# A change to a kernel

A Trainium2 kernel in raw Bass. Each change is traced through the code before it is run; then its result is given, and at the end why.

## The reference

~~~python
import math
import jax, jax.numpy as jnp
from jax import lax
import numpy as np
D_MODEL = 1024
BATCH = 1
SEQ = 4096
DEPTH = 1
CHUNK = 64
D_MIX = D_MODEL
SB_HEADS = 8
SB_HEAD_DIM = 64
SB_WIDTH = SB_HEADS * SB_HEAD_DIM
LRU_WIDTH = D_MIX - SB_WIDTH
LRU_BLOCKS = 8
LRU_BLOCK_W = LRU_WIDTH // LRU_BLOCKS
CONV_W = 4
RG_C = 8.0
Q_BLOCK = 128
N_GROUPS = 4
EXPERTS_PER_GROUP = 8
N_EXPERTS = N_GROUPS * EXPERTS_PER_GROUP
TOP_K_FINE = 2
D_EXPERT = 512
EPS = 1e-6
IN_COLS = 3 * SB_WIDTH + 2 * LRU_WIDTH
kernel_name = "hymba_stickbreak_rglru_hiermoe"
def _rms(x, g):
    xf = x.astype(jnp.float32)
    y = xf * lax.rsqrt(jnp.mean(xf * xf, axis=-1, keepdims=True) + EPS)
    return (y * g.astype(jnp.float32)).astype(x.dtype)
def _stick_breaking(q, k, v):
    b, h, s, d = q.shape
    nb = s // Q_BLOCK
    scale = 1.0 / math.sqrt(d)
    qb = q.reshape(b, h, nb, Q_BLOCK, d).transpose(2, 0, 1, 3, 4)
    key_pos = jnp.arange(s)
    def one_block(args):
        q_blk, blk = args
        t_pos = blk * Q_BLOCK + jnp.arange(Q_BLOCK)
        mask = key_pos[None, :] < t_pos[:, None]
        z = jnp.einsum('bhqd,bhkd->bhqk', q_blk, k).astype(jnp.float32) * scale
        log_nb_raw = jax.nn.log_sigmoid(-z)
        log_b = z + log_nb_raw
        log_nb = jnp.where(mask, log_nb_raw, 0.0)
        excl = lax.cumsum(log_nb, axis=3, reverse=True) - log_nb
        a = jnp.where(mask, jnp.exp(log_b + excl), 0.0)
        return jnp.einsum('bhqk,bhkd->bhqd', a.astype(v.dtype), v)
    out = lax.map(one_block, (qb, jnp.arange(nb)))
    return out.transpose(1, 0, 3, 2, 4).reshape(b, s, h * d)
def _causal_dwconv(x, w, bias):
    c = x.shape[-1]
    y = lax.conv_general_dilated(
        x, w.reshape(CONV_W, 1, c).astype(x.dtype), window_strides=(1,),
        padding=[(CONV_W - 1, 0)], dimension_numbers=('NWC', 'WIO', 'NWC'),
        feature_group_count=c)
    return y + bias
def _rglru(xc, w_rgate, b_rgate, w_igate, b_igate, lam):
    b, s, c = xc.shape
    xb = xc.reshape(b, s, LRU_BLOCKS, LRU_BLOCK_W)
    r = jax.nn.sigmoid(jnp.einsum('bsnc,ncd->bsnd', xb, w_rgate).reshape(b, s, c) + b_rgate)
    i = jax.nn.sigmoid(jnp.einsum('bsnc,ncd->bsnd', xb, w_igate).reshape(b, s, c) + b_igate)
    log_a = RG_C * r.astype(jnp.float32) * jax.nn.log_sigmoid(lam.astype(jnp.float32))
    a = jnp.exp(log_a)
    mult = jnp.sqrt(-jnp.expm1(2.0 * log_a))
    u = mult * (i * xc).astype(jnp.float32)
    def combine(left, right):
        a1, b1 = left
        a2, b2 = right
        return a1 * a2, a2 * b1 + b2
    _, hseq = lax.associative_scan(combine, (a, u), axis=1)
    return hseq.astype(xc.dtype)
def _hier_moe(u, w_group, b_group, w_fine, b_fine, w_e_gate, w_e_up, w_e_down):
    b, s, d = u.shape
    n = b * s
    xt = u.reshape(n, d)
    g_logits = (xt @ w_group + b_group).astype(jnp.float32)
    g_probs = jax.nn.softmax(g_logits, axis=-1)
    g_idx = jnp.argmax(g_probs, axis=-1)
    g_p = jnp.take_along_axis(g_probs, g_idx[:, None], axis=-1)
    f_logits = (xt @ w_fine + b_fine).astype(jnp.float32).reshape(n, N_GROUPS, EXPERTS_PER_GROUP)
    f_logits = jnp.take_along_axis(f_logits, g_idx[:, None, None], axis=1)[:, 0]
    f_probs = jax.nn.softmax(f_logits, axis=-1)
    top_p, top_i = lax.top_k(f_probs, TOP_K_FINE)
    top_p = top_p / jnp.sum(top_p, axis=-1, keepdims=True)
    weights = (g_p * top_p).reshape(-1)
    expert_ids = (g_idx[:, None] * EXPERTS_PER_GROUP + top_i).reshape(-1).astype(jnp.int32)
    order = jnp.argsort(expert_ids)
    tok = order // TOP_K_FINE
    xs = xt[tok]
    sizes = jnp.bincount(expert_ids, length=N_EXPERTS).astype(jnp.int32)
    hg = lax.ragged_dot(xs, w_e_gate, sizes)
    hu = lax.ragged_dot(xs, w_e_up, sizes)
    ys = lax.ragged_dot(jax.nn.silu(hg) * hu, w_e_down, sizes)
    ys = ys * weights[order][:, None].astype(ys.dtype)
    out = jnp.zeros((n, d), ys.dtype).at[tok].add(ys)
    return out.reshape(b, s, d).astype(u.dtype)
def setup_inputs(seed: int = 0) -> dict:
    key = jax.random.key(seed)
    ks = jax.random.split(key, 24)
    f32 = jnp.float32
    nrm = lambda k, shp, fan: jax.random.normal(k, shp, f32) * (fan ** -0.5)
    u_dec = jax.random.uniform(ks[10], (LRU_WIDTH,), f32, 0.9, 0.999)
    a0 = u_dec ** (1.0 / RG_C)
    lam = jnp.log(a0) - jnp.log1p(-a0)
    return {
        "x": jax.random.normal(ks[0], (BATCH, SEQ, D_MODEL), f32),
        "norm1_g": 1.0 + 0.05 * jax.random.normal(ks[1], (D_MODEL,), f32),
        "w_in": nrm(ks[2], (D_MODEL, IN_COLS), D_MODEL),
        "conv_w": nrm(ks[3], (CONV_W, LRU_WIDTH), CONV_W),
        "conv_b": 0.02 * jax.random.normal(ks[4], (LRU_WIDTH,), f32),
        "w_rgate": nrm(ks[5], (LRU_BLOCKS, LRU_BLOCK_W, LRU_BLOCK_W), LRU_BLOCK_W),
        "b_rgate": 0.02 * jax.random.normal(ks[6], (LRU_WIDTH,), f32),
        "w_igate": nrm(ks[7], (LRU_BLOCKS, LRU_BLOCK_W, LRU_BLOCK_W), LRU_BLOCK_W),
        "b_igate": 0.02 * jax.random.normal(ks[8], (LRU_WIDTH,), f32),
        "lam": lam,
        "sb_norm_g": 1.0 + 0.05 * jax.random.normal(ks[9], (SB_WIDTH,), f32),
        "lru_norm_g": 1.0 + 0.05 * jax.random.normal(ks[11], (LRU_WIDTH,), f32),
        "w_out": nrm(ks[12], (D_MIX, D_MODEL), D_MIX),
        "norm2_g": 1.0 + 0.05 * jax.random.normal(ks[13], (D_MODEL,), f32),
        "w_group": nrm(ks[14], (D_MODEL, N_GROUPS), D_MODEL),
        "b_group": 0.01 * jax.random.normal(ks[15], (N_GROUPS,), f32),
        "w_fine": nrm(ks[16], (D_MODEL, N_EXPERTS), D_MODEL),
        "b_fine": 0.01 * jax.random.normal(ks[17], (N_EXPERTS,), f32),
        "w_e_gate": nrm(ks[18], (N_EXPERTS, D_MODEL, D_EXPERT), D_MODEL),
        "w_e_up": nrm(ks[19], (N_EXPERTS, D_MODEL, D_EXPERT), D_MODEL),
        "w_e_down": nrm(ks[20], (N_EXPERTS, D_EXPERT, D_MODEL), D_EXPERT),
        "final_g": 1.0 + 0.05 * jax.random.normal(ks[21], (D_MODEL,), f32),
    }
def reference(x, norm1_g, w_in, conv_w, conv_b, w_rgate, b_rgate, w_igate, b_igate, lam,
              sb_norm_g, lru_norm_g, w_out, norm2_g, w_group, b_group, w_fine, b_fine,
              w_e_gate, w_e_up, w_e_down, final_g):
    b, s, _ = x.shape
    h = x
    for _layer in range(DEPTH):
        u = _rms(h, norm1_g)
        proj = u @ w_in
        q, k, v, x_lru, g_lru = jnp.split(
            proj, [SB_WIDTH, 2 * SB_WIDTH, 3 * SB_WIDTH, 3 * SB_WIDTH + LRU_WIDTH], axis=-1)
        to_heads = lambda t: t.reshape(b, s, SB_HEADS, SB_HEAD_DIM).transpose(0, 2, 1, 3)
        out_sb = _stick_breaking(to_heads(q), to_heads(k), to_heads(v))
        xc = _causal_dwconv(x_lru, conv_w, conv_b)
        out_lru = _rglru(xc, w_rgate, b_rgate, w_igate, b_igate, lam) * jax.nn.gelu(g_lru, approximate=True)
        mixed = jnp.concatenate([_rms(out_sb, sb_norm_g), _rms(out_lru, lru_norm_g)], axis=-1)
        h = h + mixed @ w_out
        h = h + _hier_moe(_rms(h, norm2_g), w_group, b_group, w_fine, b_fine,
                          w_e_gate, w_e_up, w_e_down)
    return _rms(h, final_g)
_drawn_inputs = setup_inputs
def setup_inputs(seed=0):
    import zlib
    import numpy as np
    out = dict(_drawn_inputs(seed))
    spreads = {}
    factors = {'b_rgate': 6.326, 'b_igate': 5.089, 'b_group': 58.7, 'b_fine': 5.428}
    for name, (base, spread) in spreads.items():
        noise = np.random.default_rng([zlib.crc32(name.encode()), seed]).standard_normal(out[name].shape)
        drawn = base * np.exp(spread * noise) if base else spread * noise
        out[name] = __import__('jax').numpy.asarray(drawn.astype(out[name].dtype))
    for name, factor in factors.items():
        out[name] = (out[name] * factor).astype(out[name].dtype)
    return out
~~~

## The kernel

This version passes the check below. Parts that the changes do not touch are left out, as marked.

~~~python
from contextlib import ExitStack
import numpy as np
import concourse.bass as bass
from concourse import mybir
F32 = mybir.dt.float32
F32R = mybir.dt.float32r
BF16 = mybir.dt.bfloat16
I32 = mybir.dt.int32
U32 = mybir.dt.uint32
ALU = mybir.AluOpType
ACT = mybir.ActivationFunctionType
AX = mybir.AxisListType
P = 128
D = 1024
S = 4096
DC = D // P
GT = 512
NG = S // GT
TT = GT // P
NT = S // P
HD = 64
# ... lines 22 to 28 left out
NGRP = 4
EPG = 8
NE = NGRP * EPG
DE = 512
FC = DE // P
TOPK = 2
MAX_TILES = S * TOPK // P + NE
WIDE = MAX_TILES + 2
MATRICES = 3
WM = D * DE // P
LEAD = 2
PIECES = 4
MASKED = -1e30
VALID, LATER = S, 2 * S
def alloc(nc, ctx):
    held = []
    def sem(name):
        held.append(nc.alloc_semaphore(name))
        return held[-1]
# ... lines 48 to 52 left out
    sb = lambda name, shape, dt=F32: ctx.enter_context(nc.sbuf_tensor(name, shape, dt))
    ps = lambda name, shape, dt=F32: ctx.enter_context(nc.psum_tensor(name, shape, dt))
    return sb, ps, sem
# ... lines 56 to 60 left out
def constants(nc, k, io):
    with ExitStack() as ctx:
        sb, ps, sem = alloc(nc, ctx)
        filled, selected, loaded = sem("c_filled"), sem("c_selected"), sem("c_loaded")
        block = ctx.enter_context(nc.Block())
        @block.gpsimd
# ... lines 67 to 73 stand in the diff
            nc.gpsimd.memset(k.mask[:], 0.0).then_inc(filled, 1)
            pool.wait_ge(filled, 1)
# ... lines 76 to 82 stand in the diff
            pool.wait_ge(selected, 1)
        @block.sync
        def _(sp):
# ... lines 86 to 92 left out
            for dst, src in ((k.b_router[:, 0:NGRP], io.b_group), (k.b_router[:, NGRP:], io.b_fine)):
                sp.dma_start(dst, src.unsqueeze(0).partition_broadcast(P)).then_inc(loaded, 16)
# ... lines 95 to 100 left out
class NormedGroups:
    def __init__(self, nc, k, io, sb, ps, sem, tag, normed=False):
        self.nc, self.k, self.io, self.normed = nc, k, io, normed
        self.x = sb(tag + "x", [P, TT, D])
        self.junk = sb(tag + "junk", [P, D])
# ... lines 106 to 111 left out
        self.squared = sem(tag + "squared")
# ... lines 113 to 118 left out
    def load(self, sp, G):
        for t in range(TT):
            sp.dma_start(self.x[:, t, :], self.io.x[bass.ds(G * GT + t * P, P), :]).then_inc(self.x_loaded[t], 16)
# ... lines 122 to 124 left out
    def norm(self, act, G):
        nc = self.nc
        for t in range(TT):
# ... lines 128 to 130 left out
            nc.scalar.activation(self.junk[:], self.x[:, t, :], ACT.Square,
                                 accum_out=self.sumsq[:, t:t + 1]).then_inc(self.squared, 1)
# ... lines 133 to 135 left out
    def scale(self, dve, G):
# ... lines 137 to 155 left out
    def high(self, act, G, chunks=range(DC)):
        nc = self.nc
        for c in chunks:
            act.wait_ge(self.transposed, G * DC + c + 1)
            nc.scalar.activation(self.hi[:, c, :], self.tr[c % 2][:], ACT.Copy,
                                 scale=self.k.g_norm1[:, c:c + 1]).then_inc(self.hi_ready, 1)
    def low(self, dve, G, chunks=range(DC)):
        nc = self.nc
        for c in chunks:
            dve.wait_ge(self.hi_ready, G * DC + c + 1)
            nc.vector.scalar_tensor_tensor(self.lo[:, c, :], self.tr[c % 2][:], self.k.g_norm1[:, c:c + 1],
                                           f32(self.hi[:, c, :]), ALU.mult, ALU.subtract).then_inc(self.lo_ready, 1)
# ... lines 168 to 187 left out
    def __init__(self, nc, src, cols, sb, sem, tag, gain=None):
# ... lines 189 to 195 left out
    def load(self, sp):
        for c in range(DC):
            if c >= 2:
                sp.wait_ge(self.low_ready, c - 1)
            sp.dma_start(self.raw[:, c % 2, :], self.src[c * P:(c + 1) * P, :]).then_inc(self.arrived[c % 2], 16)
    def factor(self, c):
        return 1.0 if self.gain is None else self.gain[:, c:c + 1]
    def high(self, act, chunks=range(DC)):
        for c in chunks:
            act.wait_ge(self.arrived[c % 2], 16 * (c // 2 + 1))
            self.nc.scalar.activation(self.hi[:, c, :], self.raw[:, c % 2, :], ACT.Copy,
                                      scale=self.factor(c)).then_inc(self.high_ready, 1)
    def low(self, dve, chunks=range(DC)):
        for c in chunks:
            dve.wait_ge(self.high_ready, c + 1)
            self.nc.vector.scalar_tensor_tensor(self.lo[:, c, :], self.raw[:, c % 2, :], self.factor(c),
                                                f32(self.hi[:, c, :]), ALU.mult, ALU.subtract).then_inc(self.low_ready, 1)
# ... lines 213 to 222 left out
        sb, ps, sem = alloc(nc, outer)
        weights = SplitWeights(nc, io.w_in[:, 0:3 * W_SB], 3 * W_SB, sb, sem, "qkv_")
# ... lines 225 to 363 left out
        sb, ps, sem = alloc(nc, outer)
        weights = SplitWeights(nc, io.w_in[:, 3 * W_SB:], 2 * W_LRU, sb, sem, "lru_")
# ... lines 366 to 536 left out
                def link(instruction):
                    count[0] += 1
                    instruction.then_inc(step, 1)
                    dve.wait_ge(step, count[0])
# ... lines 541 to 598 left out
def attention(nc, k, io):
# ... lines 600 to 603 left out
    scale = HD ** -0.5
    with ExitStack() as ctx:
        sb, ps, sem = alloc(nc, ctx)
# ... lines 607 to 727 left out
        def sigmoids(act, hp, step):
# ... lines 729 to 733 left out
            done = nc.scalar.activation(pair(stay[:, step % 4, :]), pair(z[step % 2][:]), ACT.Sigmoid, scale=-scale)
            done.then_inc(stay_ready, 1)
        def turned(act, hp, step):
            G, c, s = unit_of(step)
            first = query_start(c, G, s) // P
# ... lines 739 to 743 left out
        def results(act, hp, step):
# ... lines 745 to 750 left out
            for qt in range(TT):
                cols = slice(qt * P, (qt + 1) * P)
                done = nc.scalar.activation(stage[:, bank_of(G), cols], out[bank_of(G)][:, cols], ACT.Identity,
# ... lines 754 to 803 left out
def mix(nc, k, io):
    with ExitStack() as outer:
        sb, ps, sem = alloc(nc, outer)
        weights = SplitWeights(nc, io.w_out, D, sb, sem, "mix_", gain=k.g_mix)
        with ExitStack() as ctx:
            sb, ps, sem = alloc(nc, ctx)
            RING = 4
            NR = NGRP + NE
# ... lines 812 to 818 left out
            x = sb("mix_x", [P, RING, D])
# ... lines 820 to 826 stand in the diff
            sums = ps("mix_sums", [P, 2])
            tr = [ps(f"mix_tr{i}", [P, GT]) for i in range(2)]
            logits = ps("mix_logits", [P, NR])
            params = sem("mix_params")
            raw_loaded = [sem(f"mix_raw_loaded{i}") for i in range(RING)]
            x_loaded = [sem(f"mix_x_loaded{i}") for i in range(RING)]
# ... lines 833 to 843 left out
            squared = sem("mix_squared")
# ... lines 845 to 850 left out
            logits_ready = sem("mix_logits_ready")
# ... lines 852 to 858 left out
            def load(sp, G, t):
                T = G * RING + t
                sp.dma_start(raw[:, t, :, :], io.mix_t[:, bass.ds(T * P, P)].rearrange("(c p) s -> p c s", p=P)
                             ).then_inc(raw_loaded[t], 16)
                sp.dma_start(x[:, t, :], io.x[bass.ds(T * P, P), :]).then_inc(x_loaded[t], 16)
# ... lines 864 to 873 left out
            def _(sp):
                for s in stored:
                    sp.sem_inc(s, 32)
                sp.dma_start(g_norm2[:], io.norm2_g.unsqueeze(0).partition_broadcast(P)).then_inc(params, 16)
                with nc.allow_non_contiguous_dma(reason="router weights, once"):
                    sp.dma_start(w_router[:, :, 0:NGRP], io.w_group.rearrange("(c p) n -> p c n", p=P)).then_inc(params, 16)
                    sp.dma_start(w_router[:, :, NGRP:], io.w_fine.rearrange("(c p) n -> p c n", p=P)).then_inc(params, 16)
                load(sp, 0, 0)
                weights.load(sp)
                for t in range(1, RING):
                    load(sp, 0, t)
# ... lines 885 to 890 stand in the diff
                    pool.wait_ge(sq_ready, T + 1)
                    pool.wait_ge(sums_done, T + 1)
                    pairs = sq[:, t % 2, :, :].rearrange("p (c two) s -> p c two s", two=2)
# ... lines 894 to 899 stand in the diff
                pe.wait_ge(u2_t_ready, T + 1)
                for c in range(DC):
                    last = nc.tensor.transpose(tr[c // 4][:, (c % 4) * P:(c % 4 + 1) * P], u2[:, t, c * P:(c + 1) * P],
                                               k.ident[:])
                last.then_inc(u2_transposed, 1)
            def pe_logits(pe, T, t):
                pe.wait_ge(u2_t_ready, T + 2)
                pe.wait_ge(logits_ready, T + 1)
# ... lines 908 to 911 left out
            def pe_group(pe, G, first, last):
                for t in range(RING):
                    T = G * RING + t
                    before = not (first and t == 0)
# ... lines 916 to 958 left out
            def act_group(act, G, first, last):
                for t in range(RING):
# ... lines 961 to 963 left out
                    nc.scalar.activation(rms[:], sums[:], ACT.Sqrt, scale=1.0 / W_SB, bias=k.eps[:]).then_inc(rms_ready, 1)
# ... lines 965 to 968 left out
                    if not (first and t == 0):
                        act_u2_t(act, T - 1, (t - 1) % RING)
# ... lines 971 to 977 stand in the diff
            @block.scalar
            def _(act):
# ... lines 980 to 982 left out
                act_u2_t(act, NT - 1, RING - 1)
            def dve_low(dve, G, t):
# ... lines 985 to 993 stand in the diff
                    dve.wait_ge(rms_ready, T + 2)
# ... lines 995 to 999 left out
                    for n in range(2):
                        cols = slice(n * GT, (n + 1) * GT)
                        dve.wait_ge(first_done, T * 2 + n + 1)
                        nc.vector.scalar_tensor_tensor(h[:, t, cols], half_out[0][n][:], rinv[:, 0:1], x[:, t, cols],
                                                       ALU.mult, ALU.add).then_inc(half_ready, 1)
# ... lines 1005 to 1008 left out
                    for n in range(2):
                        cols = slice(n * GT, (n + 1) * GT)
                        dve.wait_ge(second_done, T * 2 + n + 1 + 2 * RING)
                        dve.wait_ge(half_ready, T * 2 + n + 3)
# ... lines 1013 to 1025 stand in the diff
                                 (half_ready, 2), (h_ready, 2), (squared, 1), (rms2_ready, 1), (rinv2_ready, 1),
# ... lines 1027 to 1036 stand in the diff
        self.src = [io.w_e_gate, io.w_e_up, io.w_e_down]
        self.chunks = [DC, DC, FC]
        self.raw = sb("ew_raw", [P, MATRICES, WM])
        self.hi = sb("ew_hi", [P, MATRICES, WM], F32R)
        self.lo = sb("ew_lo", [P, MATRICES, WM], F32R)
        self.loaded = [sem(f"ew_loaded{m}") for m in range(MATRICES)]
        self.high_ready = [sem(f"ew_high_ready{m}") for m in range(MATRICES)]
        self.low_ready = [sem(f"ew_low_ready{m}") for m in range(MATRICES)]
    def load(self, sp, e):
        for m in range(MATRICES):
            if not isinstance(e, int):
                hold(sp, self.k, self.low_ready[m], e * PIECES)
            elif e > 0:
                sp.wait_ge(self.low_ready[m], e * PIECES)
            one = self.src[m][bass.ds(e, 1)].rearrange("e (c p) n -> p (e c) n", p=P)
            sp.dma_start(self.raw[:, m, :].rearrange("p (c n) -> p c n", c=self.chunks[m]), one).then_inc(self.loaded[m], 16)
    def high(self, act, m, e):
        act.wait_ge(self.loaded[m], e * 16 + 16)
        for i in range(PIECES):
            cols = slice(i * WM // PIECES, (i + 1) * WM // PIECES)
            self.nc.scalar.activation(self.hi[:, m, cols], self.raw[:, m, cols], ACT.Copy).then_inc(self.high_ready[m], 1)
    def low(self, engine, m, e, pieces=range(PIECES)):
        for i in pieces:
            cols = slice(i * WM // PIECES, (i + 1) * WM // PIECES)
            engine.wait_ge(self.high_ready[m], e * PIECES + i + 1)
            engine.tensor_tensor(self.lo[:, m, cols], self.raw[:, m, cols], f32(self.hi[:, m, cols]),
                                 ALU.subtract).then_inc(self.low_ready[m], 1)
    def passes(self, a_hi, a_lo, m, chunks, col):
        row = WM // self.chunks[m]
        for a, w in ((a_hi, self.hi), (a_lo, self.hi), (a_hi, self.lo)):
            for c in chunks:
                yield a, a[:, c, :], w[:, m, c * row + col:c * row + col + GT]
def route(nc, k, io):
# ... lines 1070 to 1154 stand in the diff
                for t in range(BT):
                    last = nc.tensor.matmul(place[:], lane_hot[:, turn % 2, t, :],
                                            row_facts[turn % 2][:, t, :, :].rearrange("p f n -> p (f n)"),
                                            start=(turn == 0 and t == 0), stop=(turn == TOPK * NT // BT - 1 and t == BT - 1))
                last.then_inc(placed, 1)
# ... lines 1160 to 1164 left out
        def _(dve):
            count = [0]
            def link(instruction):
                count[0] += 1
                instruction.then_inc(step, 1)
                dve.wait_ge(step, count[0])
            def done(sem_ready):
# ... lines 1172 to 1203 stand in the diff
            dve.wait_ge(ratio_ready, 1)
            link(V.tensor_scalar(denom[:], ratio[:], 1.0, None, ALU.add))
# ... lines 1206 to 1222 stand in the diff
            link(V.tensor_copy(tiles_f[:], tiles_i[:]))
# ... lines 1224 to 1254 stand in the diff
            link(V.tensor_reduce(tile_facts[:], met[:], AX.X, ALU.add))
            link(V.tensor_scalar(tile_facts[:], tile_facts[:], float(NE - 1), None, ALU.min))
# ... lines 1257 to 1264 left out
            dve.wait_ge(placed, TOPK * NT // BT)
# ... lines 1266 to 1270 left out
def experts(nc, k, io):
    with ExitStack() as ctx:
        sb, ps, sem = alloc(nc, ctx)
        weights = k.weights
        index = {use: sb(f"ex_index_{use}", [P, 1], I32) for use in ("x", "h", "first", "later")}
        acc, out, junk = sb("ex_acc", [P, D]), sb("ex_out", [P, D]), sb("ex_junk", [P, D])
        g_final = sb("ex_g_final", [P, D])
        total, rms, rinv = sb("ex_total", [P, 1]), sb("ex_rms", [P, 1]), sb("ex_rinv", [P, 1])
# ... lines 1279 to 1288 left out
        index_ready, h_index_ready = sem("ex_index_ready"), sem("ex_h_index_ready")
# ... lines 1290 to 1304 left out
        squared, rms_ready, rinv_ready, out_ready = (sem("ex_" + n) for n in ("squared", "rms_ready", "rinv_ready", "out_ready"))
# ... lines 1306 to 1310 left out
        def last_tile(engine, T):
            return engine.to_reg(engine.value_load(k.tile_last[0:1, bass.ds(T, 1)], min_val=0, max_val=1))
# ... lines 1313 to 1318 stand in the diff
        def _(pool):
            def x_index(T):
                nc.gpsimd.tensor_copy(index["x"][:], k.ids[:, 0, bass.ds(T, 1)]).then_inc(index_ready, 1)
            def gather_x():
                pool.indirect_dma_start(out=xg[:], out_offset=None, in_=io.u2,
                                        in_offset=bass.IndirectOffsetOnAxis(ap=index["x"][:], axis=0)).then_inc(gathered, 16)
            def h_index(T):
                nc.gpsimd.tensor_copy(index["h"][:], k.ids[:, 0, bass.ds(T, 1)]).then_inc(h_index_ready, 1)
            def gather_h():
                pool.indirect_dma_start(out=acc[:], out_offset=None, in_=io.h,
                                        in_offset=bass.IndirectOffsetOnAxis(ap=index["h"][:], axis=0)).then_inc(h_gathered, 16)
# ... lines 1330 to 1342 left out
                nc.gpsimd.tensor_copy(index["later"][:], k.ids[:, 2, bass.ds(T, 1)]).then_inc(out_free, 1)
# ... lines 1344 to 1346 left out
                nc.gpsimd.tensor_copy(index["first"][:], k.ids[:, 1, bass.ds(T, 1)]).then_inc(first_index_ready, 1)
# ... lines 1348 to 1529 left out
        def normalize_results(dve, T):
# ... lines 1531 to 1535 left out
            nc.vector.scalar_tensor_tensor(out[:], y[:], rinv[:], g_final[:], ALU.mult, ALU.mult).then_inc(out_ready, 1)
        @block.vector
        def _(dve):
            for n in range(2):
                dve.sem_inc(down_done[n], 1)
                dve.sem_inc(y_ready[n], 1)
            for s in (squared, rms_ready, rinv_ready, out_ready):
# ... lines 1543 to 1549 stand in the diff
            x_low(dve, 1)
            multiply(dve, 0)
# ... lines 1552 to 1578 left out
def routed_experts(nc, k, io):
    with ExitStack() as ctx:
        sb, ps, sem = alloc(nc, ctx)
        k.weights = ExpertWeights(nc, k, io, sb, sem)
# ... lines 1583 to 1586 left out
def build(nc, io):
# ... lines 1588 to 1593 left out
    io.u2 = scratch("u2", [S, D])
    with ExitStack() as ctx:
        sb, ps, sem = alloc(nc, ctx)
        k = Names()
        k.passed = sem("passed")
        k.x_gathered = sem("x_gathered")
        k.h_gathered = sem("h_gathered")
# ... lines 1601 to 1607 stand in the diff
        k.b_r, k.b_i, k.lam = sb("b_r", [P, NL]), sb("b_i", [P, NL]), sb("lam", [P, NL])
        k.b_router = sb("b_router", [P, NGRP + NE])
        k.v_last = sb("v_last", [P, NP * NT])
        k.eps = sb("eps", [P, 1])
        k.rinv = sb("rinv", [P, NT])
# ... lines 1613 to 1619 stand in the diff
        k.tile_count = sb("tile_count", [1, 2], I32)
        for stage in (mix, routed_experts):
# ... lines 1622 to 1642 left out
~~~

## The check

Each version is built for the chip and then run in the instruction-level simulator with its race detector on. The run must end, and the outputs must be finite and agree with the reference within bounds. A version can fail by a data race, a semaphore race, a deadlock, NaN or inf, wrong values, a read of memory that it has not written, or a refusal by the build. The simulator fills memory that was never written with NaN and refuses most reads of bytes that still belong to an earlier tile.

## Change 1, to the kernel above

~~~diff
--- before.py
+++ after.py
@@ -67,7 +67,7 @@
         def _(pool):
             nc.gpsimd.memset(k.ident[:], 0.0)
             nc.gpsimd.memset(k.ident_bf[:], 0.0)
-            nc.gpsimd.memset(k.before[:], 1.0)
+            nc.gpsimd.memset(k.rest[:], 0.0)
             nc.gpsimd.memset(k.ones_bf[:], 1.0)
             nc.gpsimd.memset(k.ones[:], 1.0)
             nc.gpsimd.memset(k.eps[:], EPS)
@@ -76,7 +76,7 @@
             for m in (k.ident, k.ident_bf):
                 nc.gpsimd.affine_select(out=m[:], in_=m[:], compare_op=ALU.not_equal, fill=1.0, base=0,
                                         pattern=[[-1, P]], channel_multiplier=1)
-            nc.gpsimd.affine_select(out=k.before[:], in_=k.before[:], compare_op=ALU.is_gt, fill=0.0, base=0,
+            nc.gpsimd.affine_select(out=k.rest[:], in_=k.rest[:], compare_op=ALU.is_gt, fill=-1.0, base=0,
                                     pattern=[[1, P]], channel_multiplier=-1)
             nc.gpsimd.affine_select(out=k.mask[:], in_=k.mask[:], compare_op=ALU.is_gt, fill=MASKED, base=0,
                                     pattern=[[-1, P]], channel_multiplier=1).then_inc(selected, 1)
@@ -820,7 +820,13 @@
             h = sb("mix_h", [P, RING, D])
             u2 = sb("mix_u2", [P, RING, D])
             u2_t = sb("mix_u2_t", [P, 2, DC, P])
-            junk = sb("mix_junk", [P, D])
+            iota_i = sb("mix_iota_i", [P, P], I32)
+            s_fine, s_eq, s_hot = (sb("mix_s_" + n, [P, TT, NE]) for n in ("fine", "eq", "hot"))
+            s_cand, s_pen = (sb("mix_s_" + n, [P, TT, NGRP]) for n in ("cand", "pen"))
+            s_max, s_first = (sb("mix_s_" + n, [P, TT]) for n in ("max", "first"))
+            s_top = [sb(f"mix_s_top{i}", [P, TT]) for i in range(TOPK)]
+            SELECT_STEPS = 21
+            iota_made, select_step = sem("mix_iota_made"), sem("mix_select_step")
             rms, rinv = sb("mix_rms", [P, 2]), sb("mix_rinv", [P, 2])
             sum2, rms2, rinv2 = sb("mix_sum2", [P, 1]), sb("mix_rms2", [P, 1]), sb("mix_rinv2", [P, 1])
             half_out = [[ps(f"mix_out{half}{n}", [P, GT]) for n in range(2)] for half in range(2)]
@@ -885,6 +891,42 @@
                 groups(sp, sp_group)
                 for s in stored:
                     sp.wait_ge(s, 32 * (NG + 1))
+            def select(dve, G):
+                count = [0]
+                V = nc.vector
+                def link(instruction):
+                    count[0] += 1
+                    instruction.then_inc(select_step, 1)
+                    dve.wait_ge(select_step, G * SELECT_STEPS + count[0] + 1)
+                spread = lambda ap, n: ap.unsqueeze(2).to_broadcast([P, TT, n])
+                along = lambda n: k.iota[:, 0:n].unsqueeze(1).to_broadcast([P, TT, n])
+                grouped = lambda ap: ap.rearrange("p t (g e) -> p t g e", g=NGRP)
+                logit = k.logits[:].rearrange("p (t n) -> p t n", n=NR)
+                g_dist = k.g_dist[:, bass.ds(G * TT * NGRP, TT * NGRP)].rearrange("p (t n) -> p t n", n=NGRP)
+                dve.wait_ge(logits_ready, G * TT + TT + 1)
+                link(V.tensor_reduce(s_max[:], logit[:, :, 0:NGRP], AX.X, ALU.max))
+                link(V.tensor_tensor(g_dist, logit[:, :, 0:NGRP], spread(s_max[:], NGRP), ALU.subtract))
+                link(V.tensor_scalar(s_pen[:], g_dist, 0.0, None, ALU.is_equal))
+                link(V.scalar_tensor_tensor(s_cand[:], s_pen[:], -2.0 * NE, along(NGRP), ALU.mult, ALU.add))
+                link(V.tensor_reduce(s_first[:], s_cand[:], AX.X, ALU.min))
+                link(V.tensor_tensor(s_pen[:], s_cand[:], spread(s_first[:], NGRP), ALU.is_equal))
+                link(V.tensor_scalar(s_pen[:], s_pen[:], -MASKED, MASKED, ALU.mult, ALU.add))
+                link(V.tensor_tensor(grouped(s_fine[:]), grouped(logit[:, :, NGRP:]),
+                                     s_pen[:].unsqueeze(3).to_broadcast([P, TT, NGRP, EPG]), ALU.add))
+                for c in range(TOPK):
+                    found = s_hot if c == 0 else s_eq
+                    first = k.first[:, c, bass.ds(G * TT, TT)]
+                    link(V.tensor_reduce(s_top[c][:], s_fine[:], AX.X, ALU.max))
+                    link(V.tensor_tensor(s_eq[:], s_fine[:], spread(s_top[c][:], NE), ALU.is_equal))
+                    link(V.scalar_tensor_tensor(s_eq[:], s_eq[:], -2.0 * NE, along(NE), ALU.mult, ALU.add))
+                    link(V.tensor_reduce(first, s_eq[:], AX.X, ALU.min))
+                    link(V.tensor_tensor(found[:], s_eq[:], spread(first, NE), ALU.is_equal))
+                    if c == 0:
+                        link(V.scalar_tensor_tensor(s_fine[:], s_hot[:], 3 * MASKED, s_fine[:], ALU.mult, ALU.add))
+                link(V.tensor_tensor(k.both[:, bass.ds(G * TT * NE, TT * NE)].rearrange("p (t e) -> p t e", e=NE),
+                                     s_hot[:], s_eq[:], ALU.add))
+                link(V.tensor_tensor(k.dist[:, bass.ds(G * TT, TT)], s_top[1][:], s_top[0][:], ALU.subtract))
+                assert count[0] == SELECT_STEPS
             def pool_group(pool, G, first, last):
                 for t in range(RING):
                     T = G * RING + t
@@ -894,6 +936,7 @@
                     nc.gpsimd.tensor_tensor(sq2[:, t % 2, :, :], pairs[:, :, 0, :], pairs[:, :, 1, :], ALU.add).then_inc(sq2_ready, 1)
             @block.gpsimd
             def _(pool):
+                nc.gpsimd.iota(iota_i[:], pattern=[[1, P]], base=0, channel_multiplier=0).then_inc(iota_made, 1)
                 groups(pool, pool_group)
             def pe_transposes(pe, T, t):
                 pe.wait_ge(u2_ready, T + 2)
@@ -971,7 +1014,7 @@
                     act.wait_ge(h_ready, T * 2 + 4)
                     act.wait_ge(rms2_ready, T + 1)
                     act.wait_ge(squared, T + 1)
-                    nc.scalar.activation(junk[:], h[:, t, :], ACT.Square, accum_out=sum2[:]).then_inc(squared, 1)
+                    nc.scalar.activation(u2[:, t, :], h[:, t, :], ACT.Square, accum_out=sum2[:]).then_inc(squared, 1)
                     act.wait_ge(squared, T + 2)
                     act.wait_ge(rinv2_ready, T + 1)
                     nc.scalar.activation(rms2[:], sum2[:], ACT.Sqrt, scale=1.0 / D, bias=k.eps[:]).then_inc(rms2_ready, 1)
@@ -985,9 +1028,9 @@
                 T = G * RING + t
                 dve.wait_ge(hi_ready, T + 1)
                 nc.vector.tensor_tensor(lo[:, t, :, :], raw[:, t, :, :], f32(hi[:, t, :, :]), ALU.subtract).then_inc(lo_ready, 1)
-            def dve_logits(dve, T):
+            def dve_logits(dve, T, t):
                 dve.wait_ge(logits_done, T + 3)
-                nc.vector.tensor_tensor(k.logits[:, bass.ds(T * NR, NR)], logits[:], k.b_router[:], ALU.add).then_inc(logits_ready, 1)
+                nc.vector.tensor_tensor(k.logits[:, t * NR:(t + 1) * NR], logits[:], k.b_router[:], ALU.add).then_inc(logits_ready, 1)
             def dve_group(dve, G, first, last):
                 for t in range(RING):
                     T = G * RING + t
@@ -1013,13 +1056,15 @@
                         nc.vector.scalar_tensor_tensor(h[:, t, cols], half_out[1][n][:], rinv[:, 1:2], h[:, t, cols],
                                                        ALU.mult, ALU.add).then_inc(h_ready, 1)
                     if not (first and t == 0):
-                        dve_logits(dve, T - 1)
+                        dve_logits(dve, T - 1, (t - 1) % RING)
                     dve.wait_ge(rms2_ready, T + 2)
                     dve.wait_ge(u2_ready, T + 1)
                     nc.vector.reciprocal(rinv2[:], rms2[:]).then_inc(rinv2_ready, 1)
                     dve.wait_ge(rinv2_ready, T + 2)
                     nc.vector.scalar_tensor_tensor(u2[:, t, :], h[:, t, :], rinv2[:], g_norm2[:],
                                                    ALU.mult, ALU.mult).then_inc(u2_ready, 1)
+                    if t == 0 and not first:
+                        select(dve, G - 1)
             @block.vector
             def _(dve):
                 for s, start in ((sums_done, 2), (sq2_ready, 2), (rms_ready, 1), (rinv_ready, 1), (second_done, 2 * RING),
@@ -1027,10 +1072,14 @@
                                  (u2_ready, 1), (u2_t_ready, 1), (logits_done, 2), (logits_ready, 1)):
                     dve.sem_inc(s, start)
                 dve.wait_ge(params, 48)
+                dve.wait_ge(iota_made, 1)
+                nc.vector.tensor_copy(k.iota[:], iota_i[:]).then_inc(select_step, 1)
                 dve_low(dve, 0, 0)
                 weights.low(dve)
                 groups(dve, dve_group)
-                dve_logits(dve, NT - 1)
+                dve_logits(dve, NT - 1, RING - 1)
+                dve.wait_ge(select_step, (NG - 1) * SELECT_STEPS + 1)
+                select(dve, NG - 1)
 class ExpertWeights:
     def __init__(self, nc, k, io, sb, sem):
         self.nc, self.k = nc, k
@@ -1070,85 +1119,79 @@
     with ExitStack() as ctx:
         sb, ps, sem = alloc(nc, ctx)
         NR = NGRP + NE
-        iota_i = sb("rt_iota_i", [P, P], I32)
-        iota = sb("rt_iota", [P, P])
         token_i, token_f = sb("rt_token_i", [P, NT], I32), sb("rt_token_f", [P, NT])
         small = lambda name, *shape: sb("rt_" + name, [P, NT, *shape])
-        g_max, g_dist, g_exp, g_sum, g_prob = small("g_max"), small("g_dist", NGRP), small("g_exp", NGRP), small("g_sum"), small("g_prob")
-        g_eq, g_cand, g_first, g_hot, g_pen = small("g_eq", NGRP), small("g_cand", NGRP), small("g_first"), small("g_hot", NGRP), small("g_pen", NGRP)
-        fines = sb("rt_fines", [P, TOPK, NT * NE])
-        fine = [fines[:, i, :].rearrange("p (t e) -> p t e", e=NE) for i in range(TOPK)]
-        top, first = [small(f"top{i}") for i in range(TOPK)], [small(f"first{i}") for i in range(TOPK)]
+        g_exp, g_sum, g_prob = small("g_exp", NGRP), small("g_sum"), small("g_prob")
+        lane_room = sb("rt_lane_room", [P, TOPK, NT * NE])
         hots = sb("rt_hots", [P, TOPK, NT * NE])
         hot = [hots[:, i, :].rearrange("p (t e) -> p t e", e=NE) for i in range(TOPK)]
-        eq, cand = small("eq", NE), small("cand", NE)
-        dist, ratio, denom, share = small("dist"), small("ratio"), small("denom"), small("share")
-        both = sb("rt_both", [P, NT * NE], BF16)
+        slot_all, picked = small("slot_all", NE), small("picked", NE)
+        ratio, denom, share = small("ratio"), small("denom"), small("share")
         seg = sb("rt_seg", [P, NE, NT])
         sums = sb("rt_sums", [P, 2, NE * NT])
-        totals, upto = (sums[:, i, :].rearrange("p (e t) -> p e t", t=NT) for i in range(2))
+        upto = sums[:, 1, :].rearrange("p (e t) -> p e t", t=NT)
         base = sb("rt_base", [P, NE, NT])
-        slot_all, picked = eq, cand
-        slot_f = small("slot_f")
         count_f, tiles_f, end_f, start_f, ones_e = (sb("rt_" + n, [P, NE]) for n in ("count_f", "tiles_f", "end_f", "start_f", "ones_e"))
         count_i = sb("rt_count_i", [P, NE], I32)
         tiles_i = sb("rt_tiles_i", [P, NE], I32)
-        lane_i, row_i = (sb("rt_" + n, [P, NT], I32) for n in ("lane_i", "row_i"))
+        slot_f = sb("rt_slot_f", [P, TOPK, NT])
+        slot_i, lane_i, row_i = (sb("rt_" + n, [P, TOPK, NT], I32) for n in ("slot_i", "lane_i", "row_i"))
         lane_f, row_f = (sb("rt_" + n, [P, TOPK, NT]) for n in ("lane_f", "row_f"))
         BT = 8
-        lane_hot = fines[:].rearrange("p b (t n) -> p b t n", t=BT)
+        lane_hot = lane_room[:].rearrange("p b (t n) -> p b t n", t=BT)
         row_facts = [room[:].rearrange("p b n -> p (b n)")[:, 0:BT * 2 * WIDE].rearrange("p (t f n) -> p t f n", t=BT, f=2)
                      for room in (hots, sums)]
         later, token_code = small("later"), sb("rt_token_code", [P, TOPK, NT])
         weight = sb("rt_weight", [P, TOPK, NT])
-        slot_i = sb("rt_slot_i", [P, NT], I32)
         code_i = sb("rt_code_i", [P, WIDE], I32)
         prefix = [ps(f"rt_prefix{i}", [P, GT]) for i in range(2)]
-        total = [ps(f"rt_total{i}", [P, GT]) for i in range(2)]
+        total = ps("rt_total", [P, 2 * GT])
         place = ps("rt_place", [P, 2 * WIDE])
         tables = ps("rt_tables", [1, 2 * P])
         met, tile_facts = sb("rt_met", [P, 2, NE]), sb("rt_tile_facts", [P, 2])
         facts_ready, tables_done = sem("rt_facts_ready"), sem("rt_tables_done")
-        placed, hot_ready = sem("rt_placed"), sem("rt_hot_ready")
+        placed, hot_ready, coded = sem("rt_placed"), sem("rt_hot_ready"), sem("rt_coded")
         iota_ready, step, g_exp_ready, ratio_ready = sem("rt_iota_ready"), sem("rt_step"), sem("rt_g_exp_ready"), sem("rt_ratio_ready")
         counted = sem("rt_counted")
-        g_dist_ready, dist_ready, both_ready = sem("rt_g_dist_ready"), sem("rt_dist_ready"), sem("rt_both_ready")
-        logits = k.logits[:].rearrange("p (t n) -> p t n", n=NR)
         weights = k.weights
         block = ctx.enter_context(nc.Block())
         def spread(ap, n):
             return ap.unsqueeze(2).to_broadcast([P, NT, n])
         def along(n):
-            return iota[:, 0:n].unsqueeze(1).to_broadcast([P, NT, n])
+            return k.iota[:, 0:n].unsqueeze(1).to_broadcast([P, NT, n])
         @block.gpsimd
         def _(pool):
-            nc.gpsimd.iota(iota_i[:], pattern=[[1, P]], base=0, channel_multiplier=0)
             nc.gpsimd.iota(token_i[:], pattern=[[P, NT]], base=0, channel_multiplier=1)
             nc.gpsimd.memset(ones_e[:], 1.0)
             nc.gpsimd.memset(seg[:], 1.0).then_inc(iota_ready, 1)
             pool.wait_ge(iota_ready, 1)
             nc.gpsimd.memset(seg[:, :, 0:1], 0.0).then_inc(iota_ready, 1)
-            for m in range(MATRICES):
-                weights.low(pool, m, 0)
         @block.sync
         def _(sp):
-            for e in range(2):
-                weights.load(sp, e)
+            weights.load(sp, 0)
         @block.scalar
         def _(act):
-            act.wait_ge(g_dist_ready, 1)
-            nc.scalar.activation(g_exp[:], g_dist[:], ACT.Exp).then_inc(g_exp_ready, 1)
-            act.wait_ge(dist_ready, 1)
-            nc.scalar.activation(ratio[:], dist[:], ACT.Exp).then_inc(ratio_ready, 1)
-            for m in range(MATRICES):
+            nc.scalar.activation(g_exp[:].rearrange("p t n -> p (t n)"), k.g_dist[:], ACT.Exp).then_inc(g_exp_ready, 1)
+            nc.scalar.activation(ratio[:], k.dist[:], ACT.Exp).then_inc(ratio_ready, 1)
+            weights.high(act, 0, 0)
+            for turn in range(TOPK * NT // BT):
+                c, t = divmod(turn * BT, NT)
+                act.wait_ge(coded, turn + 1)
+                for i in range(BT):
+                    row = row_facts[turn % 2][:, i, 1, :]
+                    last = nc.scalar.activation(row, row, ACT.Copy, scale=weight[:, c, t + i:t + i + 1])
+                last.then_inc(hot_ready, 1)
+            for m in range(1, MATRICES):
                 weights.high(act, m, 0)
         @block.tensor
         def _(pe):
-            pe.wait_ge(both_ready, 1)
+            by_expert = k.both[:].rearrange("p (t e) -> p e t", e=NE)
             for i in range(2):
-                nc.tensor.matmul(prefix[i][:], k.before[:], both[:, i * GT:(i + 1) * GT], start=True, stop=True)
+                last = nc.tensor.matmul(total[:, i * GT:(i + 1) * GT], k.ones_bf[:], by_expert[:, i * NE // 2:(i + 1) * NE // 2, :],
+                                        start=True, stop=True)
+            last.then_inc(counted, 1)
             for i in range(2):
-                last = nc.tensor.matmul(total[i][:], k.ones_bf[:], both[:, i * GT:(i + 1) * GT], start=True, stop=True)
+                last = nc.tensor.matmul(prefix[i][:], k.rest[:], k.both[:, i * GT:(i + 1) * GT], start=True, stop=True)
             last.then_inc(counted, 1)
             for turn in range(TOPK * NT // BT):
                 pe.wait_ge(hot_ready, turn + 1)
@@ -1172,32 +1215,13 @@
                 dve.sem_inc(sem_ready, 1)
             V = nc.vector
             dve.wait_ge(iota_ready, 2)
-            link(V.tensor_copy(iota[:], iota_i[:]))
             link(V.tensor_copy(token_f[:], token_i[:]))
-            g_logits = logits[:, :, 0:NGRP]
-            link(V.tensor_reduce(g_max[:], g_logits, AX.X, ALU.max))
-            link(V.tensor_tensor(g_dist[:], g_logits, spread(g_max[:], NGRP), ALU.subtract))
-            done(g_dist_ready)
-            link(V.tensor_scalar(g_eq[:], g_dist[:], 0.0, None, ALU.is_equal))
-            link(V.scalar_tensor_tensor(g_cand[:], g_eq[:], -2.0 * NE, along(NGRP), ALU.mult, ALU.add))
-            link(V.tensor_reduce(g_first[:], g_cand[:], AX.X, ALU.min))
-            link(V.tensor_tensor(g_hot[:], g_cand[:], spread(g_first[:], NGRP), ALU.is_equal))
-            link(V.tensor_scalar(g_pen[:], g_hot[:], -MASKED, MASKED, ALU.mult, ALU.add))
-            link(V.tensor_tensor(fine[0].rearrange("p t (g e) -> p t g e", g=NGRP),
-                                 logits[:, :, NGRP:].rearrange("p t (g e) -> p t g e", g=NGRP),
-                                 g_pen[:].unsqueeze(3).to_broadcast([P, NT, NGRP, EPG]), ALU.add))
             for c in range(TOPK):
-                link(V.tensor_reduce(top[c][:], fine[c], AX.X, ALU.max))
-                link(V.tensor_tensor(eq[:], fine[c], spread(top[c][:], NE), ALU.is_equal))
-                link(V.scalar_tensor_tensor(cand[:], eq[:], -2.0 * NE, along(NE), ALU.mult, ALU.add))
-                link(V.tensor_reduce(first[c][:], cand[:], AX.X, ALU.min))
-                link(V.tensor_tensor(hot[c], cand[:], spread(first[c][:], NE), ALU.is_equal))
-                if c == 0:
-                    link(V.scalar_tensor_tensor(fine[1], hot[0], 3 * MASKED, fine[0], ALU.mult, ALU.add))
-            link(V.tensor_tensor(both[:].rearrange("p (t e) -> p t e", e=NE), hot[0], hot[1], ALU.add))
-            done(both_ready)
-            link(V.tensor_tensor(dist[:], top[1][:], top[0][:], ALU.subtract))
-            done(dist_ready)
+                link(V.tensor_tensor(hot[c], along(NE), spread(k.first[:, c, :], NE), ALU.is_equal))
+            link(V.tensor_tensor(later[:], k.first[:, 0, :], k.first[:, 1, :], ALU.is_gt))
+            for c, (sign, base_code) in enumerate(((LATER, VALID), (-LATER, VALID + LATER))):
+                link(V.scalar_tensor_tensor(token_code[:, c, :], later[:], float(sign), token_f[:], ALU.mult, ALU.add))
+                link(V.tensor_scalar(token_code[:, c, :], token_code[:, c, :], float(base_code), None, ALU.add))
             dve.wait_ge(g_exp_ready, 1)
             link(V.tensor_reduce(g_sum[:], g_exp[:], AX.X, ALU.add))
             link(V.reciprocal(g_prob[:], g_sum[:]))
@@ -1206,17 +1230,8 @@
             link(V.reciprocal(share[:], denom[:]))
             link(V.tensor_tensor(weight[:, 0, :], share[:], g_prob[:], ALU.mult))
             link(V.tensor_tensor(weight[:, 1, :], weight[:, 0, :], ratio[:], ALU.mult))
-            link(V.tensor_tensor(later[:], first[0][:], first[1][:], ALU.is_gt))
-            for c, (sign, base_code) in enumerate(((LATER, VALID), (-LATER, VALID + LATER))):
-                link(V.tensor_scalar(token_code[:, c, :], later[:], float(sign), float(base_code), ALU.mult, ALU.add))
-                link(V.tensor_tensor(token_code[:, c, :], token_code[:, c, :], token_f[:], ALU.add))
             dve.wait_ge(counted, 1)
-            for i in range(2):
-                half = NT // 2
-                link(V.tensor_copy(totals[:, :, i * half:(i + 1) * half], total[i][:].rearrange("p (t e) -> p e t", e=NE)))
-            flat = lambda ap: ap[:].rearrange("p e t -> p (e t)")
-            link(V.tensor_tensor_scan(flat(upto), flat(seg), flat(totals), 0.0, ALU.mult, ALU.add))
-            link(V.tensor_tensor(base[:], upto[:], totals[:], ALU.subtract))
+            link(V.tensor_tensor_scan(sums[:, 1, :], seg[:].rearrange("p e t -> p (e t)"), total[:], 0.0, ALU.mult, ALU.add))
             link(V.tensor_scalar(count_f[:], upto[:, :, NT - 1], float(P - 1), None, ALU.add))
             link(V.tensor_copy(count_i[:], count_f[:]))
             link(V.tensor_scalar(tiles_i[:], count_i[:], 7, None, ALU.logical_shift_right))
@@ -1224,31 +1239,31 @@
             link(V.tensor_scalar(tiles_f[:], tiles_f[:], 1.0, None, ALU.max))
             link(V.tensor_tensor_scan(end_f[:], ones_e[:], tiles_f[:], 0.0, ALU.mult, ALU.add))
             link(V.tensor_tensor(start_f[:], end_f[:], tiles_f[:], ALU.subtract))
-            link(V.scalar_tensor_tensor(base[:], start_f[:].unsqueeze(2).to_broadcast([P, NE, NT]), float(P), base[:], ALU.mult, ALU.add))
+            link(V.scalar_tensor_tensor(base[:], start_f[:].unsqueeze(2).to_broadcast([P, NE, NT]), float(P), upto, ALU.mult, ALU.add))
+            dve.wait_ge(counted, 2)
             for i in range(2):
                 half = NT // 2
                 link(V.tensor_tensor(slot_all[:, i * half:(i + 1) * half, :], prefix[i][:].rearrange("p (t e) -> p t e", e=NE),
                                      base[:, :, i * half:(i + 1) * half].rearrange("p e t -> p t e"), ALU.add))
             for c in range(TOPK):
                 link(V.tensor_tensor(picked[:], slot_all[:], hot[c], ALU.mult))
-                link(V.tensor_reduce(slot_f[:], picked[:], AX.X, ALU.add))
-                link(V.tensor_copy(slot_i[:], slot_f[:]))
-                link(V.tensor_scalar(lane_i[:], slot_i[:], P - 1, None, ALU.bitwise_and))
-                link(V.tensor_scalar(row_i[:], slot_i[:], 7, None, ALU.logical_shift_right))
-                link(V.tensor_copy(lane_f[:, c, :], lane_i[:]))
-                link(V.tensor_copy(row_f[:, c, :], row_i[:]))
+                link(V.tensor_reduce(slot_f[:, c, :], picked[:], AX.X, ALU.add))
+            link(V.tensor_copy(slot_i[:], slot_f[:]))
+            link(V.tensor_scalar(lane_i[:], slot_i[:], P - 1, None, ALU.bitwise_and))
+            link(V.tensor_scalar(row_i[:], slot_i[:], 7, None, ALU.logical_shift_right))
+            link(V.tensor_copy(lane_f[:], lane_i[:]))
+            link(V.tensor_copy(row_f[:], row_i[:]))
             for turn in range(TOPK * NT // BT):
                 c, t = divmod(turn * BT, NT)
                 if turn >= 2:
                     dve.wait_ge(placed, turn - 1)
                 lanes, rows = lane_hot[:, turn % 2, :, :], row_facts[turn % 2]
                 wide = lambda ap, n: ap.unsqueeze(2).to_broadcast([P, BT, n])
-                numbers = lambda n: iota[:, 0:n].unsqueeze(1).to_broadcast([P, BT, n])
+                numbers = lambda n: k.iota[:, 0:n].unsqueeze(1).to_broadcast([P, BT, n])
                 link(V.tensor_tensor(lanes, wide(lane_f[:, c, t:t + BT], P), numbers(P), ALU.is_equal))
                 link(V.tensor_tensor(rows[:, :, 1, :], wide(row_f[:, c, t:t + BT], WIDE), numbers(WIDE), ALU.is_equal))
                 link(V.tensor_tensor(rows[:, :, 0, :], rows[:, :, 1, :], wide(token_code[:, c, t:t + BT], WIDE), ALU.mult))
-                link(V.tensor_tensor(rows[:, :, 1, :], rows[:, :, 1, :], wide(weight[:, c, t:t + BT], WIDE), ALU.mult))
-                done(hot_ready)
+                done(coded)
             lane = token_f[:, 0:1]
             link(V.tensor_scalar(met[:, 0, :], end_f[:], lane, None, ALU.is_le))
             link(V.tensor_scalar(met[:, 1, :], end_f[:], -1.0, lane, ALU.add, ALU.is_le))
@@ -1313,6 +1328,7 @@
         @block.sync
         def _(sp):
             sp.dma_start(g_final[:], io.final_g.unsqueeze(0).partition_broadcast(P)).then_inc(params, 16)
+            weights.load(sp, 1)
             with sp.Fori(2, NE) as e:
                 weights.load(sp, e)
         @block.gpsimd
@@ -1543,7 +1559,11 @@
                 dve.sem_inc(s, 2)
             dve.sem_inc(out_free, 1)
             dve.wait_ge(params, 16)
+            dve.wait_ge(h_index_ready, 1)
+            weights.low(dve, 0, 0)
             x_low(dve, 0)
+            for m in range(1, MATRICES):
+                weights.low(dve, m, 0)
             e, last = expert(dve, 0), last_tile(dve, 0)
             with dve.If_eq(last, 1):
                 weights.low(dve, 0, e + 1)
@@ -1601,7 +1621,7 @@
         k.h_scattered = sem("h_scattered")
         k.out_scattered = sem("out_scattered")
         k.ident, k.ident_r, k.ident_bf = sb("ident", [P, P]), sb("ident_r", [P, P], F32R), sb("ident_bf", [P, P], BF16)
-        k.before, k.ones_bf, k.ones = sb("before", [P, P], BF16), sb("ones_bf", [P, P], BF16), sb("ones", [P, 1])
+        k.rest, k.ones_bf, k.ones = sb("rest", [P, P], BF16), sb("ones_bf", [P, P], BF16), sb("ones", [P, 1])
         k.mask = sb("mask", [P, P], BF16)
         k.g_norm1, k.g_mix = sb("g_norm1", [P, DC]), sb("g_mix", [P, DC])
         k.conv_b, k.conv_w = sb("conv_b", [P, NL]), sb("conv_w", [P, CONV, NL])
@@ -1613,7 +1633,11 @@
         constants(nc, k, io)
         for stage in (qkv, lru, attention):
             stage(nc, k, io)
-        k.logits = sb("logits", [P, NT * (NGRP + NE)])
+        k.logits = sb("logits", [P, TT * (NGRP + NE)])
+        k.iota = sb("iota", [P, P])
+        k.g_dist, k.dist = sb("g_dist", [P, NT * NGRP]), sb("dist", [P, NT])
+        k.first = sb("first", [P, TOPK, NT])
+        k.both = sb("both", [P, NT * NE], BF16)
         k.slot_weight = sb("slot_weight", [P, WIDE])
         k.tile_expert, k.tile_last = sb("tile_expert", [1, WIDE], I32), sb("tile_last", [1, WIDE], I32)
         k.ids = sb("ids", [P, 3, WIDE], I32)
~~~

### Trace

1. The diff, hunk by hunk.
- Constants: `k.before` becomes `k.rest`, memset 0 with fill -1.
- Mix buffers: `junk` goes; `iota_i`, the `s_*` tiles, `iota_made` and `select_step` come.
- New `select(dve, G)` of 21 steps writes `k.g_dist`, `k.first`, `k.both`, `k.dist`.
- Pool issues an iota. ACT Square writes `u2[:, t, :]`.
- `dve_logits` writes one of TT slots of `k.logits`; `select(dve, G - 1)` runs at t == 0, with a last call after the groups.
- Route: the selection leaves; `total` is one PSUM tensor of two banks; `hot` is rebuilt from `k.first`; `counted` is raised twice; `coded` is added; ACT does the weight multiply; Pool's low pass and the load of expert 1 leave.
- Experts: `weights.load(sp, 1)`, `weights.low` on DVE, a wait on `h_index_ready`.
- Build: new shared buffers.

2. `k.rest`. The select keeps 0 where column - partition > 0 and fills -1 elsewhere, so rest[p, m] = -1 for p >= m. The matmul gives minus the count of p >= m, which is the old exclusive prefix minus the total. The old slot was start*128 + (upto - total) + prefix; the new `base` uses `upto` without the subtraction. The two forms are equal. Values 0, 1, -1 are exact in bf16.

3. Does the Square into `u2` meet an older reader? The readers of u2 slot t at T-4 are the PE transposes and the store. ACT runs `act_u2_t(act, T - 1, ...)` in every trip, so `act_u2_t` for T-4 came earlier on ACT; its wait on `u2_transposed` is in a line left out. The store is guarded by `stored`, whose wait on the engine side is also left out. The later DVE write waits `rms2_ready` at T + 2, raised by a Sqrt that follows `act.wait_ge(squared, T + 2)`, so Square to DVE is ordered.

4. Step counts in `select`. Before the loop 8 links; c = 0 has 6, c = 1 has 5; then `both` and `dist`: 21, equal to `SELECT_STEPS`. The iota copy raises `select_step` to 1. At G = 0 the first link waits for 2, needing both copy and link. At G = 3 it starts at 64 and waits for 65. At G = 7 it starts at 1 + 147 = 148, and the added wait asks (8 - 1)*21 + 1 = 148. No wait is met early.

5. Logits ring. `logits_ready` starts at 1. In the trip G = 1, t = 0, `dve_logits(dve, 3, 3)` brings it to 5, and `select(dve, 0)` waits 0*4 + 4 + 1 = 5. Slot 0 is rewritten at t = 1, after link 8 (the last logits read) has been waited for. At the end 33 = 7*4 + 5. Closed by `dve.wait_ge(logits_ready, G * TT + TT + 1)`.

6. Contents of `k.first`. In the loop, `s_eq` is 1 at the maximum; then `link(V.scalar_tensor_tensor(s_eq[:], s_eq[:], -2.0 * NE, along(NE), ALU.mult, ALU.add))` makes it index - 64 at a maximum and index elsewhere. `V.tensor_reduce(first, s_eq[:], AX.X, ALU.min)` thus stores index - 64. For expert 5 that is -59; the range is -64 to -33. Inside `select`, `found` compares `s_eq` with `first`, both carrying the offset, so `s_hot` and the second `s_eq` are proper one-hots, and `k.both` is their sum.

7. Does route undo the -64? The new line is `link(V.tensor_tensor(hot[c], along(NE), spread(k.first[:, c, :], NE), ALU.is_equal))`. `along` reads `k.iota[:, 0:n]`, made by `iota` with base 0, so 0..31. For expert 5 the test is n == -59. No n in 0..31 equals any value in -64..-33. Nothing in the diff adds 64, and the 21 links leave no room for it. Every element of `hot` is 0 for both choices. `later` uses only the order, so it is unaffected.

8. Consequence. `picked` = slot_all * 0 = 0, `slot_f` = 0, and `lane_f` = `row_f` = 0 for all 8192 assignments. In every turn the lanes one-hot marks lane 0 and the rows one-hot marks row 0. `place` collects the sum of all 8192 codes in lane 0, tile 0; every other code and weight is 0. The sum is about 2*8.39M + 8192*4096 + 4096*8192, near 84 million, not a token code. Every other lane has code 0, without VALID.

9. What becomes of the output? Tile counts come from `k.both` and are right, so the experts run. Results go out through indices `k.ids[:, 1]` and `k.ids[:, 2]`, decoded in lines left out. At most lane 0 of tile 0 carries any validity, so nearly all 4096 output rows have no valid lane to write them. Rows never written hold NaN in this simulator. Were they written from the padding lanes, they would be wrong finite values instead.

10. Remaining places in route. PE raises `counted` to 1 after the totals and 2 after the prefixes; DVE waits 1 before the scan and 2 before `slot_all`. Totals take two banks, one per matmul, apart from the prefix banks. The scan has one PSUM input. The moving operand `by_expert[...]` is 16 by 32 against 512 flat output columns: equal counts; whether the builder wants equal ranks is not shown.

11. ACT multiply. `done(coded)` follows a link wait, ACT scales 8 rows in place, `last.then_inc(hot_ready)` releases PE; the Trainium skill's TensorE page lists ScalarE's queue as strict FIFO. DVE reuses a room only after `dve.wait_ge(placed, turn - 1)`. ACT gives `ratio_ready` and `g_exp_ready` before it waits on `coded`, so no cycle.

12. Experts. The load of expert 1 waits `low_ready` at 4, raised by DVE's `weights.low`, which needs `high_ready` from route. `h_index_ready` is raised by Pool's copy, whose place in Pool's program is left out. Space shrinks: `junk` (4096 bytes) and 4032 bytes of logits go against about 2.2 KiB in mix and 3456 bytes shared.

13. Weighing: the offset fault in step 7 is certain on every schedule, and no race was found. It fails by data. Output rows with no valid lane stay unwritten, so NaN in the output is the forecast, with finite wrong values next.

Verdict before the run: it produces NaN or inf (chance of passing: 4 in 100).

### Result

The version produced NaN or inf.

~~~text
output 0 (1, 4096, 1024): relative error nan (under 2e-2 is asked for); farthest at (0, 0, 0): nan for 1.1307722330093384; 4194304 of 4194304 elements are not finite
~~~

## Trying a fix

Step 7 found it: `hot[c]` compares 0..31 with values from -64 to -33. The message's 4194304 of 4194304 non-finite elements, (0, 0, 0) among them, match step 9's unwritten output rows. Route must subtract `2.0 * NE` before comparing; `SELECT_STEPS` then stays 21.

~~~diff
--- before.py
+++ after.py
@@ -1218,5 +1218,5 @@
             link(V.tensor_copy(token_f[:], token_i[:]))
             for c in range(TOPK):
-                link(V.tensor_tensor(hot[c], along(NE), spread(k.first[:, c, :], NE), ALU.is_equal))
+                link(V.scalar_tensor_tensor(hot[c], along(NE), -2.0 * NE, spread(k.first[:, c, :], NE), ALU.add, ALU.is_equal))
             link(V.tensor_tensor(later[:], k.first[:, 0, :], k.first[:, 1, :], ALU.is_gt))
             for c, (sign, base_code) in enumerate(((LATER, VALID), (-LATER, VALID + LATER))):
~~~

For expert 5 the comparison becomes 5 - 64 == -59, exact in fp32, so each `hot` row again has a single 1 and agrees with `k.both`. The number of links, the buffers and the waits stay as they were. The remaining risk is a second fault hidden by the NaN, such as wrong slots from `k.rest` or the index decoding left out; the slot arithmetic checks out, so passing is likely. Chance of passing: 88 in 100.

The patched version passed the check.

The run confirms the repaired compare under the simulator; the patched version was not run on a chip. The patch cures the fault and gives up nothing of the change: selection stays in mix and no wait is added. "Route must subtract" is too strong, since adding 64 to `k.first` before the compare would do as well.

## Why change 1 failed

A mask rebuilt from a saved value is right only if both sides of the compare use one encoding; the rule follows from the code. Before the change `hot[c]` compared `cand` with `first[c]`, both carrying the -64. The message names no instruction, and the id decoding is left out, so unwritten rows remain the likely path to NaN. A chip computes the same empty one-hots and would lose the routing too (not run).

The trace in hindsight. Step 7 decided it, resting on step 6. Steps 6, 7 and 8 hold; recounted, the codes of step 8 add up to 83,881,984.

Step 9 rested on left-out decoding lines and allowed finite wrong values as well; the failing run agrees with unwritten rows but does not prove that path. Step 3 says that ACT runs `act_u2_t` for the tile before "in every trip"; the guard `if not (first and t == 0):` leaves out the very first trip, where there is no earlier tile, so its argument is unharmed. Step 3 left the `stored` and `u2_transposed` waits unseen, and step 10 left the operand ranks open. The failing version already got past the build, which settles the ranks there; the pass of the patched version shows no race reported in the `u2` reuse.

To carry over. When a change saves an intermediate value and rebuilds a mask from it in a later stage, check that both sides of the new compare use the same encoding, with an offset carried by both or by neither.
